# A change to a kernel

A Trainium2 kernel in raw Bass. Each change is traced through the code before it is run; then its result is given, and at the end why.

## The inputs

From the reference program:

~~~python
D_MODEL = 1024
BATCH = 1
SEQ = 256
DEPTH = 2
GRID_W = 64
CTX_LEN = 256
HEAD_DIM = 64
FOURIER_GROUPS = 4
FOURIER_GROUP_CH = 64
FOURIER_W = FOURIER_GROUPS * FOURIER_GROUP_CH
G_HEADS = 8
G_KV = 2
G_GROUP = G_HEADS // G_KV
W_HEADS = 4
W_KV = 2
W_GROUP = W_HEADS // W_KV
WINDOW = 128
Q_BLOCK = 128
N_BRANCH = 3
SPLIT_SIZES = (FOURIER_W,
               G_HEADS * HEAD_DIM, G_KV * HEAD_DIM, G_KV * HEAD_DIM,
               W_HEADS * HEAD_DIM, W_KV * HEAD_DIM, W_KV * HEAD_DIM,
               N_BRANCH * D_MODEL)
IN_W = sum(SPLIT_SIZES)
ROPE_THETA = 10000.0
N_EXPERTS = 16
CAPACITY_FACTOR = 2
EXPERT_FF = D_MODEL
EPS = 1e-6
NEG_INF = -1e30
DEPTH_2 = 1
CHUNK = 64
GLA_HEADS = 4
GLA_DK = 64
GLA_DV = 128
GLA_INNER = GLA_HEADS * GLA_DV
GLA_RANK = 16
GLA_GATE_NORM = 16.0
SSD_HEADS = 8
SSD_P = 64
SSD_N = 64
SSD_GROUPS = 2
SSD_INNER = SSD_HEADS * SSD_P
SSD_CONV_DIM = SSD_INNER + 2 * SSD_GROUPS * SSD_N
CONV_K = 3
D_MIX = GLA_INNER + SSD_INNER
def setup_inputs(seed=0):
    out = dict(first_inputs(seed))
    for name, value in second_inputs(seed + 1).items():
        if name != "x":
            out[name + "_2"] = value
    return out
def setup_inputs(seed=0):
    import zlib
    import numpy as np
    out = dict(_drawn_inputs(seed))
    spreads = {}
    factors = {'b_ada': 3.889,
     'norm1_g': 3.868,
     'q_norm_g': 8.0,
     'k_norm_g': 8.0,
     'sink': 8.0,
     'norm2_g': 2.735,
     'conv_b_2': 5.67,
     'gla_bg_f_2': 4.813,
     'gla_bg_b_2': 4.282,
     'd_skip_2': 4.48}
    for name, (base, spread) in spreads.items():
        noise = np.random.default_rng([zlib.crc32(name.encode()), seed]).standard_normal(out[name].shape)
        drawn = base * np.exp(spread * noise) if base else spread * noise
        out[name] = __import__('jax').numpy.asarray(drawn.astype(out[name].dtype))
    for name, factor in factors.items():
        out[name] = (out[name] * factor).astype(out[name].dtype)
    return out
~~~

## The kernel

This version passes the check below. Parts that the changes do not touch are left out, as marked.

~~~python
from contextlib import ExitStack
import numpy as np
import concourse.bass as bass
from concourse import mybir
F32 = mybir.dt.float32
ACT = mybir.ActivationFunctionType
ALU = mybir.AluOpType
AX = mybir.AxisListType.X
P = 128
D = 1024
KD = D // P
KH = KD // 2
SEQ = 256
TILES = 4
DEPTH = 2
# ... lines 16 to 31 left out
def constants():
    parts, at = [], 0
# ... lines 34 to 41 left out
    put("ident", np.eye(P))
# ... lines 43 to 80 left out
    def step(self, name, k=1):
# ... lines 82 to 94 left out
        before = self.holder.get(r)
# ... lines 96 to 104 left out
        self.turn.remove(r)
def stream_of(t):
    return t // 2
def build(nc: bass.Bass, A, out):
    with ExitStack() as ctx:
        def sb(name, *shape):
            return ctx.enter_context(nc.sbuf_tensor(name, [P, *shape], F32))
        class Sems:
            def __init__(self):
                self.made = {}
            def __call__(self, name):
                if name not in self.made:
                    self.made[name] = ctx.enter_context(nc.semaphore(name))
                return self.made[name]
        S = Sems()
        X = sb("x_tokens", TILES, D)
        ring = sb("weight_ring", RING, SLOT)
        const = sb("const", sum(n for _, n in CONST.values()))
        gate_rows = sb("gate_rows", 4, 512)
        row_tmp = gate_rows[:, 3, :]
        arena = sb("arena", 23552)
        vec_in = sb("vec_in", 4, P)
        vecs = sb("vecs", 4, P)
# ... lines 128 to 133 stand in the diff
        vec_rows = sb("vec_rows", 2, 3, KD)
        sinks = sb("sinks", 2, 4)
        small = sb("small", 176)
        banks = [ctx.enter_context(nc.psum_tensor(f"bank{i}", [P, 512], F32)) for i in range(2 * POOL)]
        pool_banks = {"D": banks[:POOL], "A": banks[POOL:]}
        def bank_of(pool, n):
            return pool_banks[pool][(n - 1) % POOL]
        def C(name, *dims):
            at, n = CONST[name]
            v = const[:, at:at + n]
            if len(dims) == 2:
                v = v.rearrange("p (a b) -> p a b", a=dims[0])
            return v
        def area(at, *dims):
            n = int(np.prod(dims))
            v = arena[:, at:at + n]
            if len(dims) == 2:
                v = v.rearrange("p (a b) -> p a b", a=dims[0])
            if len(dims) == 3:
                v = v.rearrange("p (a b c) -> p a b c", a=dims[0], b=dims[1])
            return v
        ident = C("ident")
# ... lines 156 to 207 left out
        for l in range(DEPTH):
# ... lines 209 to 211 left out
        for at, ap in ((0, A["norm_mix_pre_2"][0]), (8, A["norm_ffn_pre_2"][0]), (16, A["c_2"][0]), (24, A["c_ctx_2"]),
                       (32, A["b_mod_2"][0]), (80, A["conv_b_2"][0]), (86, A["gla_bg_f_2"][0]), (88, A["gla_bg_b_2"][0])):
# ... lines 214 to 217 left out
        for l in range(DEPTH):
# ... lines 219 to 234 left out
        block = ctx.enter_context(nc.Block())
# ... lines 236 to 246 left out
        def wide(r):
            return slot(r).rearrange("p (k n) -> p k n", n=D)
        def slot_view(r, width=512):
            return slot(r).rearrange("p (k n) -> p k n", n=width)
        EARLY_STEPS, LATE_STEPS = mod_steps()
        LAYERS = [
            dict(w_mod=A["w_ada"][0], b_mod=A["b_ada"], row=0),
            dict(w_mod=A["w_ada"][1], b_mod=A["b_ada"], row=1),
            dict(w_mod=A["w_mod_2"][0], b_mod=A["b_mod_2"], row=0),
# ... lines 256 to 272 left out
        cum_s = sb("ssd_prefix_sums", 514)
# ... lines 274 to 280 left out
        seg = (hT[:, 2:5, SEQ:512], hT[:, 5:8, SEQ:512])
# ... lines 282 to 318 left out
        rows2 = sb("gla_ssd_gains", 648)
# ... lines 320 to 339 left out
        def pe_block2(pe, T, next_slot, release, turn, turn_pair, bank, dense, broadcast_gate):
            due = T.step
            turn_pair(xnb)
            def rows_of(pool, r, c0, m, first=False):
                b = bank(pool)
                for k in range(KD):
                    if first and k % KH == 0:
# ... lines 347 to 397 left out
            def own_half(name, t, b, half):
                w = own_weights(name)
                for k in range(KH * half, KH * half + KH):
# ... lines 401 to 427 left out
            def row_out(h):
                for row in (h, 8 + h):
                    pe.wait_ge(S("freeA"), due("freeA"))
                    b = bank_of("A", T.n["freeA"])
                    pe.matmul(b[:, 0:258], ident[0:16, row:row + 1].to_broadcast([16, P]), cum_s[0:16, 0:258],
# ... lines 433 to 494 left out
            for g in range(2):
                for n in range(2):
                    q = 64 * g + 32 * n
                    b = bank("A")
                    pe.matmul(b[:, :], ident[q:q + 2, q:q + 1].to_broadcast([2, P]), gate_rows[q:q + 2, 2, :],
# ... lines 500 to 518 left out
            for c0 in range(0, D_FF, 512):
# ... lines 520 to 523 left out
                for blk in range(min(4, (D_FF - c0) // P)):
                    pe.wait_ge(S("freeD"), due("freeD"))
                    b = bank_of("D", T.n["freeD"])
                    for n, r in enumerate((rg, ru)):
                        for k in range(KD):
                            if c0 == 0 and blk == 0 and n == 0 and k % KH == 0:
# ... lines 530 to 559 left out
        def dve_block2(dve, T, modulate_stream):
# ... lines 561 to 570 left out
                dve.tensor_copy(x_raw[:, blk, :], b[:, 0:SEQ]).then_inc(S("freeD"), 1)
# ... lines 572 to 578 left out
                dve.tensor_scalar(xbc[:, blk, :], x_raw[:, blk, :], tap(1, 1), None, ALU.mult).then_inc(S("dve_step"), 1)
# ... lines 580 to 598 left out
            dve.tensor_scalar(dt_raw[0:16, :], b[0:16, 0:SEQ], dt_bias, None, ALU.add).then_inc(S("freeD"), 1)
# ... lines 600 to 607 left out
                dve.tensor_scalar(gates[:, n, :], b[:, 0:SEQ], vecs[:, 2, 86 + n:87 + n], None, ALU.add).then_inc(S("freeD"), 1)
# ... lines 609 to 615 left out
                dve.tensor_scalar(qc[:, blk, :], b[:, 0:SEQ], SCALE, None, ALU.mult).then_inc(S("freeD"), 1)
# ... lines 617 to 621 left out
            dve.tensor_scalar(a_rows[0:16, :], dt_rows[0:16, :], neg_a, None, ALU.mult).then_inc(S("dve_step"), 1)
# ... lines 623 to 626 left out
            dve.tensor_tensor_scan(lat[:, 1:257], a_rows[0:16, :], a_rows[0:16, :], 0.0, ALU.add, ALU.min).then_inc(S("dve_step"), 1)
            dve.wait_ge(S("dve_step"), due("dve_step"))
            dve.tensor_copy(decays[0:16, 0, :], lat[:, 1:257]).then_inc(S("dve_step"), 1)
# ... lines 630 to 633 left out
            dve.scalar_tensor_tensor(out=gates, in0=gates, scalar=0.0, in1=gate_tmp, op0=ALU.min, op1=ALU.subtract).then_inc(S("dve_step"), 1)
            dve.wait_ge(S("dve_step"), due("dve_step"))
            dve.tensor_scalar(gates, gates, 1.0 / 16.0, None, ALU.mult).then_inc(S("dve_step"), 1)
# ... lines 637 to 640 left out
                dve.tensor_tensor_scan(cum_g[:, 2 * n, 1:257], gates[:, n, :], gates[:, n, :], 0.0, ALU.add, ALU.min).then_inc(S("dve_step"), 1)
# ... lines 642 to 645 left out
                dve.tensor_copy(QD[:, blk, :], f[:, 1:257]).then_inc(S("dve_step"), 1)
# ... lines 647 to 658 left out
                dve.tensor_tensor(v[:, 0, :, :, 1, :], f1[:, :, :, 1, :], mf, ALU.subtract).then_inc(S("dve_step"), 1)
                dve.wait_ge(S("dve_step"), due("dve_step"))
                dve.tensor_tensor(v[:, 0, :, :, 0, :], mb, b0[:, :, :, 0, :], ALU.subtract).then_inc(S("dve_step"), 1)
                dve.wait_ge(S("dve_step"), due("dve_step"))
                dve.tensor_tensor(v[:, 1, :, :, 0, :], mf, f1[:, :, :, 0, :], ALU.subtract).then_inc(S("dve_step"), 1)
# ... lines 664 to 669 left out
                dve.tensor_tensor(v[:, 0], v[:, 0], qc, ALU.mult).then_inc(S("dve_step"), 1)
# ... lines 671 to 682 left out
                        dve.tensor_copy(att8[:, par, :], b[:, :]).then_inc(S("freeD"), 1)
# ... lines 684 to 689 left out
                        dve.tensor_tensor(dst, src, mask.unsqueeze(1).to_broadcast([P, 4, P]), ALU.mult).then_inc(S("freeD"), 1)
# ... lines 691 to 703 left out
                dve.tensor_tensor(QD[:, 2 * d:2 * d + 2, :], QD[:, 2 * d:2 * d + 2, :], qc, ALU.mult).then_inc(S("dve_step"), 1)
# ... lines 705 to 711 left out
                dve.tensor_tensor(bc_g[:, 0:4:3, :], tiles_[:, 0:4:3, :], C("after").unsqueeze(1).to_broadcast([P, 2, P]), ALU.mult).then_inc(S("dve_step"), 1)
# ... lines 713 to 716 left out
                dve.tensor_copy(bc_g[:, 1:3, :], tiles_[:, 1:3, :]).then_inc(S("freeD"), 1)
# ... lines 718 to 721 left out
            dve.tensor_copy(cols[:, 0:160], b[:, 0:160]).then_inc(S("freeD"), 1)
# ... lines 723 to 742 left out
                    dve.tensor_tensor(y, y, tmp, ALU.add).then_inc(S("dve_step"), 1)
# ... lines 744 to 748 left out
                dve.tensor_tensor(y, y, lev_tmp, ALU.add).then_inc(S("dve_step"), 1)
# ... lines 750 to 760 left out
                dve.tensor_scalar(iv[:, 0:n], sc[:, 0:n], 1.0 / width, EPS, ALU.mult, ALU.add).then_inc(S("dve_step"), 1)
# ... lines 762 to 764 left out
            def col(j, n):
                return cols[:, 80 * j + n:80 * j + n + 1]
            def head_weights(h):
                dve.wait_ge(S("seg_exp_ready"), due("seg_exp_ready"))
                w = W[:, h % 3, :]
                s = seg[h % 2]
                products = BC[:, h // 4, :]
                for out_, src, scalar, by in ((w[:, 0:128], s[:, 0, 0:128], col(0, h), products[:, 0:128]),
                                              (s[:, 1, 128:256], s[:, 1, 128:256], col(0, 8 + h), BC_back[:, h // 4, 0:128]),
                                              (w[:, 128:256], s[:, 0, 128:256], col(0, h), products[:, 128:256]),
                                              (w[:, 256:384], s[:, 2, 0:128], col(1, 8 + h), products[:, 256:384]),
                                              (w[:, 384:512], s[:, 1, 0:128], col(1, h), products[:, 384:512]),
                                              (s[:, 2, 128:256], s[:, 2, 128:256], col(1, 8 + h), BC_back[:, h // 4, 128:256])):
                    dve.scalar_tensor_tensor(out=out_, in0=src, scalar=scalar, in1=by, op0=ALU.mult, op1=ALU.mult).then_inc(S("dve_step"), 1)
# ... lines 779 to 788 left out
                dve.tensor_copy(o, b[:, :]).then_inc(S("freeD"), 1)
                dve.wait_ge(S("freeD"), due("freeD"))
                dve.tensor_tensor(prod2, o, o, ALU.mult).then_inc(S("dve_step"), 1)
                dve.wait_ge(S("dve_step"), due("dve_step"))
                dve.tensor_reduce(sc[:, 4 * t:4 * t + 4], prod2.rearrange("p (h v) -> p h v", h=4), AX, ALU.add).then_inc(S("dve_step"), 1)
# ... lines 794 to 802 left out
                dve.tensor_tensor(o3, o3, gla_gain.unsqueeze(1).to_broadcast([P, 4, P]), ALU.mult).then_inc(S("dve_step"), 1)
                dve.wait_ge(S("dve_step"), due("dve_step"))
                dve.tensor_tensor(o, o, silu_r[:, h - 2, :], ALU.mult).then_inc(S("dve_step"), 1)
# ... lines 806 to 810 left out
                dve.tensor_tensor(y, y, intra[:, :, own], ALU.add).then_inc(S("dve_step"), 1)
# ... lines 812 to 819 left out
                dve.tensor_tensor(o3, o3, bc(rs[:, 4 * g:4 * g + 4], P), ALU.mult).then_inc(S("dve_step"), 1)
# ... lines 821 to 834 left out
                dve.tensor_copy(oT2[:, k, :], b[:, 0:SEQ]).then_inc(S("freeD"), 1)
# ... lines 836 to 843 left out
                dve.tensor_scalar(iv[:, t:t + 1], c, 1.0 / D, iv[:, t:t + 1] if n else EPS, ALU.mult, ALU.add).then_inc(S("dve_step"), 1)
# ... lines 845 to 848 left out
                dve.tensor_tensor(Y[:, t, n * 512:n * 512 + 512], b[:, :], gate3_b[:, g, n * 512:n * 512 + 512], ALU.mult).then_inc(S("freeD"), 1)
# ... lines 850 to 887 left out
        def act_block2(act, T, square, root_tile, modulate_stream, log1p_exp_neg_abs):
# ... lines 889 to 930 left out
            for n, blk in enumerate((4, 5, 0, 1, 2, 3)):
                act.wait_ge(S("conv_ready"), due("conv_ready"))
                act.activation(xbc[:, blk, :], xbc[:, blk, :], ACT.Silu, bias=vecs[:, 2, 80 + blk:81 + blk]).then_inc(S("act_step"), 1)
# ... lines 934 to 958 left out
            def head_exp(h):
                if h > 1:
                    act.wait_ge(S("w_ready"), h - 1)
                s = seg[h % 2]
                act.wait_ge(S("fullA"), due("fullA"))
                b = bank_of("A", T.n["fullA"])
                act.activation(s[:, 0, :], b[:, 1:257], ACT.Relu, scale=-1.0, bias=cols[:, 16 + h:17 + h]).then_inc(S("act_step"), 1)
                act.wait_ge(S("act_step"), due("act_step"))
                act.activation(s[:, 1, 0:128], b[:, 129:257], ACT.Relu, scale=-1.0, bias=cols[:, 96 + h:97 + h]).then_inc(S("freeA"), 1)
# ... lines 968 to 970 left out
                act.activation(s[:, 1, 128:256], b[:, 0:128], ACT.Relu, bias=back_cols[:, h:h + 1]).then_inc(S("act_step"), 1)
                act.wait_ge(S("act_step"), due("act_step"))
                act.activation(s[:, 2, :], b[:, 0:256], ACT.Relu, bias=back_cols[:, 8 + h:9 + h]).then_inc(S("freeA"), 1)
# ... lines 974 to 1052 left out
                    act.wait_ge(S("out_ready_rows"), 2 * t + n + 1)
                    act.dma_start(out[0, t * P:t * P + P, n * 512:n * 512 + 512], X[:, t, n * 512:n * 512 + 512]).then_inc(S("out_stored"), 16)
            act.wait_ge(S("out_stored"), 64)
        rows2_loads = [(gla_gain, A["gla_norm_2"][0].partition_broadcast(P)), (ssd_gain, A["ssd_norm_2"][0].partition_broadcast(P)),
                       (skip_gain, A["d_skip_2"][0].partition_broadcast(P))]
        for at, d in ((0, "f"), (8, "b")):
            rows2_loads.append((small[at:at + 8, 100:101], A[f"dt_bias_{d}_2"][0].rearrange("(h a) -> h a", a=1)))
            rows2_loads.append((small[at:at + 8, 101:102], A[f"a_log_{d}_2"][0].rearrange("(h a) -> h a", a=1)))
        N_ROWS2 = len(rows2_loads)
        @block.tensor
        def _(pe):
            T = Tally()
            due = T.step
            def release(pool, units=1):
                for _ in range(units):
                    released.append(("full" + pool, T.n["free" + pool]))
            def release_half(mm, units):
                mm.then_inc(S("half_read"), 1)
                T.step("half_read")
                for _ in range(units):
                    released.append(("half_read", T.n["half_read"]))
            slots = Slots()
            def next_slot():
# ... lines 1076 to 1084 stand in the diff
                    pe.wait_ge(S(f"slot_landed{r0}"), due(f"slot_landed{r0}", 16))
                    r1 = next_slot()
                    pe.wait_ge(S(f"slot_landed{r1}"), due(f"slot_landed{r1}", 16))
                    for k in range(KH):
                        for half, r in ((0, r0), (1, r1)):
# ... lines 1090 to 1100 stand in the diff
                    for k in range(KD):
# ... lines 1102 to 1110 stand in the diff
            def turn_streams(src, tiles, strided=False):
                for k in range(KD):
                    pool = "DA"[k % 2]
                    pe.wait_ge(S("free" + pool), due("free" + pool))
                    b = bank_of(pool, T.n["free" + pool])
                    for t in tiles:
                        mm = turn(b[:, t * P:t * P + P], src[:, t, every8(k) if strided else slice(k * P, k * P + P)])
                        if t == tiles[-1]:
                            mm.then_inc(S("full" + pool), 1)
            def dense(pool, t, r, lhs, c0=0, c1=512, ks=KD, signal=None):
                pe.wait_ge(S("free" + pool), due("free" + pool))
                b = bank_of(pool, T.n["free" + pool])
                for k in range(ks):
                    mm = pe.matmul(b[:, 0:c1 - c0], lhs[:, k, t * P:t * P + P], slot_view(r)[:, k, c0:c1],
                                   start=(k == 0), stop=(k == ks - 1))
                mm.then_inc(S("full" + pool), 1)
                return mm
            def broadcast_gate(l, g, streams):
                for s in range(streams):
                    for n in range(2):
                        q = 64 * g + 32 * n
                        rows_ = slice(q, q + 2)
                        pe.wait_ge(S("freeD"), due("freeD"))
                        b = bank_of("D", T.n["freeD"])
                        pe.matmul(b[:, :], ident[rows_, q + s:q + s + 1].to_broadcast([2, P]), gate_rows[rows_, l, :],
# ... lines 1136 to 1272 left out
            def dense_half(b, t, r, lhs, half):
                for k in range(KH * half, KH * half + KH):
# ... lines 1275 to 1295 left out
            def spread_shifts():
                pe.wait_ge(S("shift_sums_ready"), due("shift_sums_ready"))
                b = bank("D")
                for s in range(2):
                    mm = pe.matmul(b[:, s * E:s * E + E], ident[0:2, s:s + 1].to_broadcast([2, P]), shift_sums, start=True, stop=True)
# ... lines 1301 to 1336 left out
            def broadcast_gate2(l, streams):
                for s in range(streams):
                    for n in range(2):
                        q = 64 + 32 * n
                        b = bank("A")
                        pe.matmul(b[:, :], ident[q:q + 2, q + s:q + s + 1].to_broadcast([2, P]), gate_rows[q:q + 2, l, :],
# ... lines 1343 to 1355 left out
            def attention(l, streams):
# ... lines 1357 to 1369 left out
                if -1 in LATE_STEPS[l]:
                    mod_step(*LATE_STEPS[l][-1])
# ... lines 1372 to 1378 left out
                for step, (s, t, grp) in enumerate(groups):
# ... lines 1380 to 1392 left out
                    turned = T.n["freeA"]
                    probs_turned_jobs[l, step] = turned
# ... lines 1395 to 1399 left out
                    pe.wait_ge(S("freeA"), POOL + turned)
# ... lines 1401 to 1409 left out
                    if step in LATE_STEPS[l]:
                        mod_step(*LATE_STEPS[l][step])
                return T.n["freeA"]
            def experts(l):
# ... lines 1414 to 1456 left out
                def gate_up_lone(e, half, b):
# ... lines 1458 to 1461 left out
                    for k in range(KH):
                        for n in range(2):
                            for c, r in ((64 * n, rg), (64 * n + 32, ru)):
                                mm = pe.matmul(b[c:c + R, :], xgT[1][:, KH * half + k, e, :], wide(r)[:, k, n * 512:n * 512 + 512],
                                               start=(half == 0 and k == 0), stop=(half == 1 and k == KH - 1))
# ... lines 1467 to 1471 left out
                def gate_up_both(e, half, banks_):
# ... lines 1473 to 1476 left out
                    for k in range(KH):
                        for n in range(2):
                            for c, r in ((0, rg), (64, ru)):
                                mm = pe.matmul(banks_[n][c:c + R, :], xgT[l][:, KH * half + k, e, 0:R], wide(r)[:, k, n * 512:n * 512 + 512],
                                               start=(half == 0 and k == 0), stop=(half == 1 and k == KH - 1))
                            if half == 1 and k == KH - 1:
# ... lines 1483 to 1493 left out
                def down(e):
# ... lines 1495 to 1497 left out
                    for half in range(2):
                        r = next_slot()
                        pe.wait_ge(S(f"slot_landed{r}"), due(f"slot_landed{r}", 16))
                        for k in range(KH):
                            for n in range(2):
                                mm = pe.matmul(b[64 * n:64 * n + R, :], hidT[:, KH * half + k, 0:R], wide(r)[:, k, n * 512:n * 512 + 512],
                                               start=(half == 0 and k == 0), stop=(half == 1 and k == KH - 1))
# ... lines 1505 to 1595 left out
                def broadcast_final_gain():
                    pe.wait_ge(S("final_gain_landed"), 2 * 16)
                    for q in (0, 32):
                        b = bank("A")
                        pe.matmul(b[:, :], ident[q:q + 2, q:q + 1].to_broadcast([2, P]), gate_rows[q:q + 2, 0, :],
# ... lines 1601 to 1608 left out
                late = bank("D")
                late_job = T.n["freeD"]
                pair = next_pair(0)
# ... lines 1612 to 1616 left out
                gate_up(0, 0, pair)
                for k in range(5, KD):
                    gather(l, last, k, late if k == 6 else bank("A"), "DA"[k % 2])
# ... lines 1620 to 1623 left out
                gate_up(0, 1, pair)
# ... lines 1625 to 1627 left out
                for e in range(E):
                    turned = next_bank()
                    if e + 1 < E:
                        pair = next_pair(e + 1)
                        gate_up(e + 1, 0, pair)
                    turn_hidden(e, turned)
                    if l == 0 and e == 0:
                        turn_picks(0, 0, "A")
                        turn_picks(0, 1, "A")
                        put_copied[0] = T.n["freeA"]
                        broadcast_gate2(0, 2)
                    if e + 1 < E:
                        gate_up(e + 1, 1, pair)
                    if e == 4:
                        pe.wait_ge(S("freeA"), POOL + put_copied[l])
                    if e % 4 == 0 and e:
                        pe.wait_ge(S("out_ready"), due("out_ready", 4))
                        scatter(e // 4 - 1)
                    if l and e == 6:
                        broadcast_final_gain()
                    down(e)
                    if l:
                        context_piece(e)
                pe.wait_ge(S("out_ready"), due("out_ready", 4))
                scatter(3)
                slots.drop(RING)
            pe.wait_ge(S("ident_landed"), 16)
            pe.wait_ge(S("vecs0_landed"), 16 * N_VEC0)
            pe.wait_ge(S("small_ready"), due("small_ready"))
# ... lines 1657 to 1674 stand in the diff
                experts(l)
            pe_block2(pe, T, next_slot, release, turn, turn_pair, bank, dense, broadcast_gate)
        @block.sync
        def _(sp):
            T = Tally()
            due = T.step
            slots = Slots()
            layer = [0]
            def load(*pieces):
                r, before = slots.take()
                if before is not None:
                    signal, jobs = released[before]
                    sp.wait_ge(S(signal), jobs)
                elif r >= RING:
                    signal, jobs = extra_free[layer[0], r]
                    sp.wait_ge(S(signal), jobs)
                for dst, src in pieces:
                    sp.dma_start(dst(r), src).then_inc(S(f"slot_landed{r}"), 16)
            def load_cols(w, c0, c1):
                wd = c1 - c0
                load((lambda r: slot_view(r)[:, :, 0:wd], big(w, c0, c1)))
            def load_mod_step(cur, turned):
                if cur:
                    w = LAYERS[cur[0]]["w_mod"][:, cur[1] * D:cur[1] * D + D].rearrange("(h k p) n -> h p k n", h=2, p=P)
                    for half in range(2):
                        load((lambda r: wide(r), w[half]))
# ... lines 1701 to 1704 left out
            for step in EARLY_STEPS:
                load_mod_step(*step)
            sp.wait_ge(S("gate_rows_clear"), 1)
            for l, L in enumerate(LAYERS):
                for g in range(2):
                    for n in range(2):
                        src = L["b_mod"][L["row"], (2 + 3 * g) * D + 512 * n:(2 + 3 * g) * D + 512 * n + 512]
                        q = 64 * g + 32 * n
                        sp.dma_start(gate_rows[q:q + 2, l, :], src.partition_broadcast(2)).then_inc(S("gate_bias_landed"), 16)
            for l in range(DEPTH):
# ... lines 1715 to 1722 left out
                for step in LATE_STEPS[l].values():
# ... lines 1724 to 1737 left out
                def load_gate_up(e):
                    for half in range(2):
                        for name in ("w_gate_e", "w_up_e"):
                            load((lambda r: wide(r), halves[name][e, half]))
                layer[0] = l
                slots.add(RING, 4)
                if l:
                    slots.lend(BORROWED, 5)
                slots.holder.pop(RING, None)
                load_gate_up(0)
                for e in range(E):
                    if e + 1 < E:
                        load_gate_up(e + 1)
                    for half in range(2):
                        load((lambda r: wide(r), halves["w_down_e"][e, half]))
                    if l and e == 2:
                        load_cols(A["w_in_2"][0], B_X, B_X + 512)
                    if l and e == 3:
                        load_outer()
                    if l and e == 4:
                        load_cols(A["w_in_2"][0], B_K, B_K + 256)
                    if l and e == 5:
# ... lines 1760 to 1765 stand in the diff
            due = T.step
            def norm(dst, tiles):
                for t in tiles:
                    dve.tensor_tensor_reduce(dst[:, t, :], X[:, t, :], X[:, t, :], 1.0, 0.0, ALU.mult, ALU.add,
                                             ss[:, t:t + 1]).then_inc(S("dve_step"), 1)
                    dve.wait_ge(S("dve_step"), due("dve_step"))
                n = len(tiles)
                dve.tensor_scalar(inv[:, 0:n], ss[:, 0:n], 1.0 / D, EPS, ALU.mult, ALU.add).then_inc(S("dve_step"), 1)
                dve.wait_ge(S("dve_step"), due("dve_step"))
                dve.reciprocal(inv[:, 0:n], inv[:, 0:n]).then_inc(S("inv_ready"), 1)
                dve.wait_ge(S("inv_ready"), due("inv_ready"))
                dve.wait_ge(S("rstd_ready"), due("rstd_ready"))
# ... lines 1778 to 1784 stand in the diff
                    b = bank_of("D", T.n["fullD"])
                    if cur == (0, 2):
                        dve.wait_ge(S("gate_bias_landed"), due("gate_bias_landed", 12 * 16))
                    q = 64 * (seg // 3 if seg % 3 == 2 else seg % 3)
                    g = gate_rows[q:q + 34, l if seg % 3 == 2 else 3, :]
                    if seg % 3 == 2:
                        dve.tensor_tensor(g, b[0:34, :], g, ALU.add).then_inc(S("dve_step"), 1)
                    else:
                        dve.tensor_copy(g, b[0:34, :]).then_inc(S("dve_step"), 1)
                    dve.wait_ge(S("dve_step"), due("dve_step"))
                    dve.tensor_tensor(g, b[64:98, :], g, ALU.add).then_inc(S("freeD"), 1)
                    dve.wait_ge(S("freeD"), due("freeD"))
                    if seg % 3 != 2:
                        dve.memset(flag, 0.0).then_inc(S("seg_row_ready"), 1)
# ... lines 1799 to 1811 stand in the diff
                        dve.wait_ge(S("dve_step"), due("dve_step"))
            def modulate(dst, which, streams):
                for k in range(0, KD, 2):
                    dve.wait_ge(S("fullD"), due("fullD"))
                    b = bank_of("D", T.n["fullD"])
                    for s in range(streams):
                        signal = "freeD" if s == streams - 1 else "dve_step"
                        dve.tensor_scalar(dst[:, k, s * SEQ:s * SEQ + SEQ], b[:, s * SEQ:s * SEQ + SEQ],
                                          mod_cols[:, which, 0, k, s:s + 1], mod_cols[:, which, 1, k, s:s + 1],
                                          ALU.mult, ALU.add).then_inc(S(signal), 1)
                        dve.wait_ge(S(signal), due(signal))
                    dve.memset(flag, 0.0).then_inc(S("hT_ready_dve"), 1)
                    dve.wait_ge(S("hT_ready_dve"), due("hT_ready_dve"))
            def heads_norm(l, own):
                dve.wait_ge(S(f"smalls_landed_{l}"), 16 * N_SMALL)
                spans = [(t, 0 if t in own else 8) for t in range(TILES)]
                for t, h0 in spans:
                    n = 10 - h0
                    z = Z[:, t, GQ + h0 * HD:GQ + 10 * HD]
                    sq = head_sq[:, 0:n * HD]
                    dve.tensor_tensor(sq, z, z, ALU.mult).then_inc(S("dve_step"), 1)
                    dve.wait_ge(S("dve_step"), due("dve_step"))
                    dve.tensor_reduce(head_ss[:, 10 * t + h0:10 * t + 10], sq.rearrange("p (h d) -> p h d", d=HD),
                                      AX, ALU.add).then_inc(S("dve_step"), 1)
                    dve.wait_ge(S("dve_step"), due("dve_step"))
                dve.tensor_scalar(head_inv, head_ss, 1.0 / HD, EPS, ALU.mult, ALU.add).then_inc(S("dve_step"), 1)
# ... lines 1838 to 1847 left out
                        dve.tensor_tensor(z3, z3, rs, ALU.mult).then_inc(S("dve_step"), 1)
                        dve.wait_ge(S("dve_step"), due("dve_step"))
                        dve.tensor_tensor(z3, z3, qk_gain[:, l, which, :].unsqueeze(1).to_broadcast([P, n, HD]), ALU.mult).then_inc(S("dve_step"), 1)
# ... lines 1851 to 1858 left out
                    dve.tensor_tensor(d, x, c, ALU.mult).then_inc(S("dve_step"), 1)
                    dve.wait_ge(S("dve_step"), due("dve_step"))
                dve.tensor_tensor(x0, tmp[0], tmp[1], ALU.subtract).then_inc(S("dve_step"), 1)
                dve.wait_ge(S("dve_step"), due("dve_step"))
                dve.tensor_tensor(x1, tmp[2], tmp[3], ALU.add).then_inc(S("dve_step"), 1)
# ... lines 1864 to 1867 left out
                dve.tensor_copy(qT[:, 0:4, t * P:t * P + P], b[:, :].rearrange("p (j i) -> p j i", i=P)).then_inc(S("freeD"), 1)
# ... lines 1869 to 1875 left out
            def attention(l, streams):
# ... lines 1877 to 1902 left out
                for step, (s, t, grp) in enumerate(groups):
# ... lines 1904 to 1913 left out
                    if step - 1 in LATE_STEPS[l]:
                        mod_step(*LATE_STEPS[l][step - 1])
# ... lines 1916 to 1919 left out
                if len(groups) - 1 in LATE_STEPS[l]:
                    mod_step(*LATE_STEPS[l][len(groups) - 1])
                dve.wait_ge(S("fullA"), probs_turned_jobs[l, len(groups) - 1])
            def mixer(l):
                own = range(TILES) if l == 0 else range(2)
                def take_z(u, tiles=(0, 2)):
                    for t in tiles:
# ... lines 1927 to 1933 left out
                        elif u:
# ... lines 1935 to 2105 left out
            def choose(s):
# ... lines 2107 to 2113 left out
                for _ in range(CAP // 8):
# ... lines 2115 to 2360 left out
                    take_last_scatter()
            dve.memset(small[:, :], 0.0).then_inc(S("dve_step"), 1)
            dve.wait_ge(S("dve_step"), due("dve_step"))
            dve.memset(w_router_pad[:, 2 * KD * E:], 0.0).then_inc(S("router_pad_clear"), 1)
            dve.wait_ge(S("router_pad_clear"), due("router_pad_clear"))
            for _ in range(POOL):
                dve.memset(flag, 0.0).then_inc(S("freeD"), 1)
                dve.wait_ge(S("freeD"), due("freeD"))
            dve.memset(gate_rows[:, :, :], 0.0).then_inc(S("gate_rows_clear"), 1)
            dve.wait_ge(S("gate_rows_clear"), due("gate_rows_clear"))
            dve.memset(ones, 1.0).then_inc(S("small_ready"), 1)
            dve.wait_ge(S("small_ready"), due("small_ready"))
            dve.memset(silu_pad[:, :], 0.0).then_inc(S("small_ready_a"), 1)
            dve.wait_ge(S("small_ready_a"), due("small_ready_a"))
            dve.wait_ge(S("fullD"), due("fullD"))
            b = bank_of("D", T.n["fullD"])
            dve.tensor_copy(vecs[:, 0, 0:VEC_ROWS[0]], b[:, 0:VEC_ROWS[0]]).then_inc(S("freeD"), 1)
            dve.wait_ge(S("freeD"), due("freeD"))
            dve.memset(flag, 0.0).then_inc(S("vecs0_ready"), 1)
            dve.wait_ge(S("vecs0_ready"), due("vecs0_ready"))
            for t in range(0, TILES, 2):
                dve.wait_ge(S("ctx_landed" if t else "x_landed"), 16)
                start_tile(t)
# ... lines 2384 to 2390 stand in the diff
                signal = "freeD" if v == 3 else "dve_step"
                dve.tensor_copy(vecs[:, v, 0:VEC_ROWS[v]], b[:, v * P:v * P + VEC_ROWS[v]]).then_inc(S(signal), 1)
                dve.wait_ge(S(signal), due(signal))
# ... lines 2394 to 2400 stand in the diff
                mixer(l)
                experts(l)
            dve_block2(dve, T, modulate_stream)
        @block.scalar
        def _(act):
            T = Tally()
            due = T.step
            def norm(n):
                act.wait_ge(S("inv_ready"), due("inv_ready"))
                act.activation(rstd[:, 0:n], inv[:, 0:n], ACT.Sqrt).then_inc(S("rstd_ready"), 1)
                act.wait_ge(S("rstd_ready"), due("rstd_ready"))
            def heads_norm():
                act.wait_ge(S("inv_ready"), due("inv_ready"))
                act.activation(head_rstd, head_inv, ACT.Sqrt).then_inc(S("rstd_ready"), 1)
                act.wait_ge(S("rstd_ready"), due("rstd_ready"))
            def modulate(dst, which, streams):
                for k in range(1, KD, 2):
                    act.wait_ge(S("fullA"), due("fullA"))
                    b = bank_of("A", T.n["fullA"])
                    for s in range(streams):
                        signal = "freeA" if s == streams - 1 else "act_step"
                        act.activation(dst[:, k, s * SEQ:s * SEQ + SEQ], b[:, s * SEQ:s * SEQ + SEQ], ACT.Identity,
                                       scale=mod_cols[:, which, 0, k, s:s + 1], bias=mod_cols[:, which, 1, k, s:s + 1]).then_inc(S(signal), 1)
# ... lines 2424 to 2426 left out
            def attention(l, streams):
                groups = [(t // 2, t, grp) for t in range(2 * streams) for grp in range(3)]
                def exponentiate(step, s, t, grp):
# ... lines 2430 to 2432 left out
                    for h in range(4):
                        signal = "exp_ready" if h == 3 and grp < 2 else "act_step"
                        act.activation(probs[:, h, 0:nk], probs[:, h, 0:nk], ACT.Exp, bias=neg[:, h:h + 1],
# ... lines 2436 to 2473 left out
            def mixer(l):
# ... lines 2475 to 2482 left out
                def take_z(u):
                    for t in range(1, TILES, 2):
# ... lines 2485 to 2491 left out
                        elif u:
# ... lines 2493 to 2543 left out
            def modulate_stream(which, s, dst, odd=1):
                for i in range(2):
                    act.wait_ge(S("fullA"), due("fullA"))
                    b = bank_of("A", T.n["fullA"])
                    for j in range(2):
# ... lines 2549 to 2551 left out
                        act.activation(dst[:, k, at:at + SEQ], b[:, j * SEQ:j * SEQ + SEQ], ACT.Identity,
                                       scale=mod_cols[:, which, 0, k, s:s + 1], bias=mod_cols[:, which, 1, k, s:s + 1]).then_inc(S(signal), 1)
# ... lines 2554 to 2561 left out
            def log1p_exp_neg_abs(dst, src):
# ... lines 2563 to 2566 left out
                act.activation(dst, dst, ACT.Ln, bias=ones[0:dst.shape[0], :]).then_inc(S("act_step"), 1)
# ... lines 2568 to 2585 left out
            def modulate_tokens(l, s):
                for i in (1, 3):
                    act.wait_ge(S("fullA"), due("fullA"))
                    b = bank_of("A", T.n["fullA"])
                    for j in range(2):
                        k = 4 * (i // 2) + 1 + 2 * j
                        signal = "freeA" if j else "act_step"
                        act.activation(h2T[l][s][:, k, :], b[:, j * SEQ:j * SEQ + SEQ], ACT.Identity,
                                       scale=mod_cols[:, 2 * l + 1, 0, k, s:s + 1], bias=zero).then_inc(S(signal), 1)
# ... lines 2595 to 2601 left out
            def take_gathered(l, s, ks):
                for k in ks:
                    act.wait_ge(S("fullA"), due("fullA"))
                    b = bank_of("A", T.n["fullA"])
                    act.activation(xgT[l][:, k, :, CAP * s:CAP * s + CAP], b[:, :].rearrange("p (e c) -> p e c", c=CAP),
                                   ACT.Identity, scale=mod_cols[:, 2 * l + 1, 0, k, s:s + 1], bias=mod_cols[:, 2 * l + 1, 1, k, s:s + 1]).then_inc(S("freeA"), 1)
                    act.wait_ge(S("freeA"), due("freeA"))
            def experts(l):
# ... lines 2610 to 2617 left out
                def scale_rows(s):
                    for t in (2 * s, 2 * s + 1):
                        act.activation(xn2[:, t, :], X[:, t, :], ACT.Identity, scale=rstd[:, t:t + 1], bias=zero).then_inc(S("gather_rows_ready"), 1)
# ... lines 2621 to 2664 left out
                def context_takes(e):
# ... lines 2666 to 2679 left out
                    if e == 3:
                        act.wait_ge(S("block2_rows_landed"), 16 * N_ROWS2)
                        b = take_bank()
                        act.activation(dt_raw_c[0:16, :], b[0:16, 0:SEQ], ACT.Identity, bias=dt_bias).then_inc(S("act_step"), 1)
# ... lines 2684 to 2689 left out
                    if e == 4:
                        for blk in range(2):
                            context_copy(kc_c[:, blk, :], take_bank()[:, 0:SEQ])
                        for d in range(2):
                            b = take_bank()
                            for blk in range(2):
                                n = 2 * d + blk
                                signal = "freeA" if blk else "act_step"
                                act.activation(gates_c[:, n, :], b[:, blk * SEQ:blk * SEQ + SEQ], ACT.Identity,
                                               bias=vecs[:, 2, 86 + n:87 + n]).then_inc(S(signal), 1)
# ... lines 2700 to 2705 left out
                    if e == 5:
# ... lines 2707 to 2709 left out
                        for blk in range(6):
                            act.activation(xbc_c[:, blk, :], xbc_c[:, blk, :], ACT.Silu, bias=vecs[:, 2, 80 + blk:81 + blk]).then_inc(S("act_step"), 1)
# ... lines 2712 to 2799 left out
            for _ in range(POOL):
# ... lines 2801 to 2823 left out
            for l in range(DEPTH):
# ... lines 2825 to 2845 left out
~~~

## The check

Each version is built for the chip and then run in the instruction-level simulator with its race detector on. The run must end, and the outputs must be finite and agree with the reference within bounds. A version can fail by a data race, a semaphore race, a deadlock, NaN or inf, wrong values, a read of memory that it has not written, or a refusal by the build. The simulator fills memory that was never written with NaN and refuses most reads of bytes that still belong to an earlier tile.

## Change 1, to the kernel above

~~~diff
--- before.py
+++ after.py
@@ -128,6 +128,7 @@
         silu_pad = sb("silu_c", 78)
         silu_c = silu_pad[:, 0:48].rearrange("p (l k s) -> p l k s", l=3, k=KD)
         mod_cols = sb("mod_cols", 3 * 2, 2, KD, 2)
+        mod_turned = sb("mod_turned", 2, 2, KD)
         w_router_pad = sb("w_router", 2 * KD * E + E)
         w_router = w_router_pad[:, 0:2 * KD * E].rearrange("p (l k e) -> p l k e", l=2, k=KD)
         qk_gain = sb("qk_gain", 2, 2, HD)
@@ -1076,9 +1077,10 @@
                 return slots.take()[0]
             def turn(dst, src):
                 return pe.transpose(dst, src, ident[0:src.shape[0], 0:src.shape[0]])
-            def mod_step(cur, turned):
+            def mod_step(cur, turned, late=True):
                 if cur:
                     l, seg = cur
+                    by_partition = late and seg % 3 != 2 and not (l < DEPTH and seg > 2)
                     pe.wait_ge(S("freeD"), due("freeD"))
                     b = bank_of("D", T.n["freeD"])
                     r0 = next_slot()
@@ -1090,11 +1092,14 @@
                             for n in range(2):
                                 at = 64 * half + 32 * n
                                 col = 2 * (KD * l + KH * half + k)
-                                mm = pe.matmul(b[at:at + 32, :], silu_pad[:, col:col + 32], wide(r)[:, k, n * 512:n * 512 + 512],
+                                row = wide(r)[:, k, n * 512:n * 512 + 512]
+                                if by_partition:
+                                    row = wide(r)[:, k, :].rearrange("q (k p) -> q p k", p=P)[:, 64 * n:64 * n + 64, :]
+                                mm = pe.matmul(b[at:at + 32, :], silu_pad[:, col:col + 32], row,
                                                start=(k == 0), stop=(k == KH - 1))
                     mm.then_inc(S("fullD"), 1)
                     release("D", 2)
-                if turned:
+                if turned and not late:
                     pe.wait_ge(S("seg_row_ready"), due("seg_row_ready"))
                     pe.wait_ge(S("freeD"), due("freeD"))
                     b = bank_of("D", T.n["freeD"])
@@ -1102,9 +1107,7 @@
                         for n in range(2):
                             base = 64 * (turned[1] % 3)
                             q, pair = slice(base, base + 34), slice(base + 32 * n, base + 32 * n + 2)
-                            if turned[0] < DEPTH and turned[1] > 2:
-                                mm = pe.matmul(b[64 * n:64 * n + 64, 2 * k:2 * k + 2], row_tmp[q, k:512:KD], ident[q, pair], start=True, stop=True)
-                            elif k // KH == n:
+                            if k // KH == n:
                                 at = (k % KH) * P
                                 mm = pe.matmul(b[:, 2 * k:2 * k + 2], row_tmp[q, at:at + P], ident[q, pair], start=True, stop=True)
                     mm.then_inc(S("fullD"), 1)
@@ -1657,18 +1660,18 @@
             b = bank("D")
             turn(b[:, 0:VEC_ROWS[0]], vec_in[0:VEC_ROWS[0], 0, :]).then_inc(S("fullD"), 1)
             pe.wait_ge(S("silu_c_ready"), due("silu_c_ready", 2))
-            mod_step(*EARLY_STEPS[0])
+            mod_step(*EARLY_STEPS[0], late=False)
             pe.wait_ge(S("vecs_landed"), 16 * (N_VEC - N_VEC0))
             b = bank("D")
             for v in range(1, 4):
                 mm = turn(b[:, v * P:v * P + VEC_ROWS[v]], vec_in[0:VEC_ROWS[v], v, :])
             mm.then_inc(S("fullD"), 1)
-            mod_step(*EARLY_STEPS[1])
+            mod_step(*EARLY_STEPS[1], late=False)
             turn_half(xn, 0, "A", 1)
             pe.wait_ge(S("silu_c_ready"), due("silu_c_ready", 4))
-            mod_step(*EARLY_STEPS[2])
+            mod_step(*EARLY_STEPS[2], late=False)
             turn_half(xn, 1, "A", 1)
-            mod_step(*EARLY_STEPS[3])
+            mod_step(*EARLY_STEPS[3], late=False)
             pe.wait_ge(S("router_pad_clear"), 1)
             for l in range(DEPTH):
                 mixer(l)
@@ -1760,6 +1763,20 @@
                         load_cols(A["w_in_2"][0], B_V, B_V + 512)
                 slots.drop(RING)
             load_block2(sp, load, load_cols, load_outer, T)
+        @block.gpsimd
+        def _(pool):
+            rows_ready = 2
+            for l in range(DEPTH):
+                for _, turned in LATE_STEPS[l].values():
+                    if turned:
+                        rows_ready += 1
+                        at = turned[1] % 3
+                        pool.wait_ge(S("seg_row_ready"), rows_ready)
+                        for n in range(2):
+                            for s in range(2):
+                                q = 64 * at + 32 * n + s
+                                pool.dma_start(mod_turned[64 * n:64 * n + 64, at, s, :],
+                                               row_tmp[q:q + 1, :].rearrange("o (p k) -> o p k", k=KD)).then_inc(S("row_turned"), 16)
         @block.vector
         def _(dve):
             T = Tally()
@@ -1778,7 +1795,7 @@
                 for t in tiles:
                     dve.tensor_scalar(dst[:, t, :], X[:, t, :], rstd[:, t:t + 1], None, ALU.mult).then_inc(S("xn_ready"), 1)
                     dve.wait_ge(S("xn_ready"), due("xn_ready"))
-            def mod_step(cur, turned):
+            def mod_step(cur, turned, late=True):
                 if cur:
                     l, seg = cur
                     dve.wait_ge(S("fullD"), due("fullD"))
@@ -1799,13 +1816,18 @@
                         dve.wait_ge(S("seg_row_ready"), due("seg_row_ready"))
                 if turned:
                     l, seg = turned
-                    dve.wait_ge(S("fullD"), due("fullD"))
-                    b = bank_of("D", T.n["fullD"])
                     col = mod_cols[:, 2 * l + seg // 3, 1 - seg % 3, :, :]
                     by_row = l < DEPTH and seg > 2
                     bias = (vec_rows[:, l, seg - 2, :] if by_row else vecs[:, l, 32 + 8 * seg:40 + 8 * seg]).unsqueeze(2).to_broadcast([P, KD, 2])
-                    dve.tensor_tensor(col, b[:, 0:16].rearrange("p (k s) -> p k s", s=2), bias, ALU.add).then_inc(S("freeD"), 1)
-                    dve.wait_ge(S("freeD"), due("freeD"))
+                    if late:
+                        dve.wait_ge(S("row_turned"), due("row_turned", 4 * 16))
+                        dve.tensor_tensor(col, mod_turned[:, seg % 3, :, :].rearrange("p s k -> p k s"), bias, ALU.add).then_inc(S("dve_step"), 1)
+                        dve.wait_ge(S("dve_step"), due("dve_step"))
+                    else:
+                        dve.wait_ge(S("fullD"), due("fullD"))
+                        b = bank_of("D", T.n["fullD"])
+                        dve.tensor_tensor(col, b[:, 0:16].rearrange("p (k s) -> p k s", s=2), bias, ALU.add).then_inc(S("freeD"), 1)
+                        dve.wait_ge(S("freeD"), due("freeD"))
                     if seg % 3 == 1:
                         gain = (vec_rows[:, l, 0, :] if by_row else vecs[:, l, 8 * (seg // 3):8 * (seg // 3) + 8]).unsqueeze(2).to_broadcast([P, KD, 2])
                         dve.scalar_tensor_tensor(out=col, in0=col, scalar=1.0, in1=gain, op0=ALU.add, op1=ALU.mult).then_inc(S("dve_step"), 1)
@@ -2384,7 +2406,7 @@
                 start_tile(t + 1)
                 finish_tile(t)
                 finish_tile(t + 1)
-            mod_step(*EARLY_STEPS[0])
+            mod_step(*EARLY_STEPS[0], late=False)
             dve.wait_ge(S("fullD"), due("fullD"))
             b = bank_of("D", T.n["fullD"])
             for v in range(1, 4):
@@ -2394,7 +2416,7 @@
             dve.memset(flag, 0.0).then_inc(S("vecs_ready"), 1)
             dve.wait_ge(S("vecs_ready"), due("vecs_ready"))
             for step in EARLY_STEPS[1:]:
-                mod_step(*step)
+                mod_step(*step, late=False)
             dve.memset(flag, 0.0).then_inc(S("mod_cols_ready"), 1)
             dve.wait_ge(S("mod_cols_ready"), due("mod_cols_ready"))
             for l in range(DEPTH):
~~~

### Trace

1. Hunks in order.
 - `mod_turned`: a new SBUF buffer, [128, 2, 2, 8] F32, 128 bytes per partition.
 - PE `mod_step`: gains `late=True`. Late segments 0 and 1, and the non-gate ones of layer 2, get a permuted moving operand. The turning matmuls run only when not late, and their strided arm is gone.
 - PE prologue: four early calls pass `late=False`.
 - New gpsimd block: per late `turned`, a wait on `seg_row_ready`, then four DMAs from `row_tmp` into `mod_turned`, each adding 16 to `row_turned`.
 - DVE `mod_step`: a late `turned` waits `row_turned` and adds the bias from `mod_turned`, with no PSUM bank. The early calls pass `late=False`.

2. Does the new buffer fit and get written before it is read? It adds 128 bytes per partition; no space sum is done here. Index `at` is 0 or 1 for the segments that are turned (`seg % 3 != 2`), within its first size 2. Per `at`, the four DMAs cover n = 0, 1 (partitions 0 to 63 and 64 to 127) and s = 0, 1, eight elements each: all 128 × 16 values that DVE reads. Coverage is complete once all four have landed.

3. Does the permutation put channels in the right partitions? For `by_partition`, `"q (k p) -> q p k"` with p = 128, cut at `64 * n:64 * n + 64`, puts channel 128k + p at row position 8(p − 64n) + k. The moving operand has 64 × 8 = 512 columns, one bank's worth. The DMA's `"o (p k) -> o p k"` puts position 8i + k in partition 64n + i, column k: channel 128k + p lands at [p, k], matching `vecs[:, l, 32 + 8 * seg:40 + 8 * seg]`. For l < 2 and seg > 2 the row stays unpermuted, so partition 64n + i gets channel 512n + 8i + k. That is what the removed `row_tmp[q, k:512:KD]` gave, and it matches `vec_rows`. Values agree.

4. Are the source rows right? The matmul's `at = 64 * half + 32 * n`; DVE sums `b[0:34]` and `b[64:98]` into `gate_rows[q:q + 34, 3, :]`, so rows q + 32n + s hold stream s, half n. The DMA's `q = 64 * at + 32 * n + s` selects exactly these.

5. Do the bank counts still agree? Late turns drop a `freeD` wait and `fullD` increment on PE, and a `fullD` wait and `freeD` increment on DVE, in the same place. Both tallies move together. PE also loses its wait on `seg_row_ready`; its reader of `row_tmp` went with it, and the pool's wait takes over.

6. Are the DMAs legal? They go SBUF to SBUF in one dtype from the GpSimd queue, and the destination's partitions are dim 0. The source has shape [1, 64, 8] against a destination of [64, 8]; counts are equal at 512. Whether the builder wants equal ranks is not shown, and no finding rests on it.

7. Can the pool read `row_tmp` before it is written? DVE's second write into g, the add, raises `freeD`, is waited for, and only then does `dve.memset(flag, 0.0)` raise `seg_row_ready`. The pool starts at `rows_ready = 2` and waits for 3 at its first late turn, which fits two early turned rows; `mod_steps()` itself is left out. Closed by that wait, given that count.

8. Now the wait on `row_turned`: `due("row_turned", 4 * 16)` gives 64, 128, 192 and so on, on one semaphore for every turn. Can increments of turn j + 1 arrive before DVE has passed the wait for turn j? DVE's `mod_step(cur, turned)` runs `cur` first, and its end raises `seg_row_ready` when `seg % 3 != 2`. Only then does it wait for `turned`.

9. Run a pair in which the current segment is 4 and the turned one is 3. This pairing is an inference, because `mod_steps()` is not printed. It fits the code: `cur` and `turned` are separate arguments, PE did the new row's matmuls before turning the old one, and `row_tmp` has separate bases 0 and 64 for `seg % 3` of 0 and 1, which allow two rows to be pending.
 - Call segment 3's row number j. `seg_row_ready` = j lets the pool issue its four DMAs, worth 64.
 - DVE handles segment 4 and raises `seg_row_ready` to j + 1. It has not yet waited for segment 3's 64.
 - The pool has no wait on `row_turned`. Its next `pool.wait_ge(S("seg_row_ready"), rows_ready)` is met and four more DMAs add to the same semaphore.
 - DVE now waits for the first set's total, while up to 128 can be arriving from both sets.

10. Does one queue close this? All eight DMAs come from the pool, but the Trainium skill's DMA page says that DMAs through the same engine are not ordered in completion and that nothing orders the 16 engines among themselves. It describes this very case: two DMAs in flight on one semaphore can fill a wait meant for the first, and each in-flight slot should have its own semaphore. Three and a half DMAs of segment 3 plus early engine increments of segment 4 can reach the threshold. Then `mod_turned[:, 0]` is read while one of its writes is pending. The separate `at` slots protect the bytes of the two sets from each other, but not the count.

11. Does time close it? Segment 3's DMAs usually land while segment 4's matmuls run, so values are likely right in a run. No instruction makes that an order: neither pool nor DVE waits for the first set before issuing, or enabling, the second.

12. Remaining places. Overwriting `row_tmp`: the next row at the same base comes after DVE's wait for the previous one in the pipelined order, so this is sound apart from the count. Reuse of `mod_turned[:, at]`: DVE waits on `dve_step` after reading and before a later `seg_row_ready`. The loop over `LATE_STEPS[l].values()` uses the dict order that the sync loader already uses.

13. Weighing: arithmetic, banks and coverage hold. The one fault is the cumulative wait on `row_turned`, which the DMAs of two turns can meet. The race it opens on `mod_turned` follows from that wait, so the semaphore race comes first. The doubt is the unprinted step list: if no late non-gate `cur` comes between an earlier row and its turn, the overlap vanishes. The forecast is a semaphore race.

Verdict before the run: it fails with a semaphore race (chance of passing: 33 in 100).

### Result

The version failed with a semaphore race.

~~~text
SemaphoreRace: DVE (I-7106) waits for semaphore $169 row_turned >= 64, which can be met by Pool (I-6649) (incremented it to 16), Pool (I-6650) (incremented it to 32), Pool (I-6651) (incremented it to 48), Pool (I-6652) (incremented it to 64) and also by Pool (I-6654) (incremented it to 80), Pool (I-6655) (incremented it to 96), Pool (I-6656) (incremented it to 112), Pool (I-6657) (incremented it to 128): on hardware the wait may pass after either.
~~~

## Trying a fix

Steps 8 to 10 found this fault. DVE I-7106 waits for `row_turned` >= 64, counting Pool I-6649 to I-6652 (16 to 64). I-6654 to I-6657 (80 to 128), the next turned row, raise the same semaphore unordered. Each `at` slot needs its own count.

~~~diff
--- before.py
+++ after.py
@@ -1777,5 +1777,5 @@
                                 q = 64 * at + 32 * n + s
                                 pool.dma_start(mod_turned[64 * n:64 * n + 64, at, s, :],
-                                               row_tmp[q:q + 1, :].rearrange("o (p k) -> o p k", k=KD)).then_inc(S("row_turned"), 16)
+                                               row_tmp[q:q + 1, :].rearrange("o (p k) -> o p k", k=KD)).then_inc(S(f"row_turned{at}"), 16)
         @block.vector
         def _(dve):
@@ -1821,5 +1821,5 @@
                     bias = (vec_rows[:, l, seg - 2, :] if by_row else vecs[:, l, 32 + 8 * seg:40 + 8 * seg]).unsqueeze(2).to_broadcast([P, KD, 2])
                     if late:
-                        dve.wait_ge(S("row_turned"), due("row_turned", 4 * 16))
+                        dve.wait_ge(S(f"row_turned{seg % 3}"), due(f"row_turned{seg % 3}", 4 * 16))
                         dve.tensor_tensor(col, mod_turned[:, seg % 3, :, :].rearrange("p s k -> p k s"), bias, ALU.add).then_inc(S("dve_step"), 1)
                         dve.wait_ge(S("dve_step"), due("dve_step"))
~~~

Each slot now counts only its own four DMAs. The next DMAs into that slot wait for a `seg_row_ready` that DVE likely raises after its wait for the previous set, so their increments are ordered. One semaphore more is needed. The main risk is a hidden second fault: late shift columns no longer end in `freeD`, and a left-out reader of `mod_cols` may have relied on that. A pass is likelier than not. Chance of passing: 84 in 100.

The patched version passed the check.

The pass confirms that one count per `at` closes the reported race. The forecast's risk for late readers of `mod_cols` did not show in the simulator; the patched version was not run on a chip. The patch cures the fault: it separates the counts and adds no wait, so two turned rows may still be in flight. It gives up one more semaphore. The forecast's order between sets of one slot is a guess at left-out lines, marked "likely", and the pass agrees with it.

## Why change 1 failed

A wait for at least a count is sound when each increment that it did not count is ordered after the wait, or after the increments that it counted. The Trainium skill's DMA page gives the reason: the engines finish independently, so each set in flight needs its own semaphore. Before the change, PE turned the row by matmuls and DVE waited on `fullD`, raised by one engine in program order.

A run on the chip could go wrong: the same page reports that two DMAs in flight on one semaphore let a wait pass early, with stale data read on trn2. For this kernel that is not run; if its wait passed early, DVE could read part of `mod_turned` before it landed.

The trace in hindsight. The deciding steps are 8 to 10. Step 9 rests on the left-out `mod_steps()`; it said so. The message settles that two sets can overlap, but not that the segments are 3 and 4. Step 7's start at 2 also leans on that list.

Step 10's "Three and a half DMAs of segment 3 plus early engine increments" is sound arithmetic: 56 + 8 = 64. The doubt in step 6 about DMA ranks is settled for the build, since the patched version keeps those operands. Step 12's "sound apart from the count" agrees with the pass, which changed nothing but the count.

To carry over. When a change adds DMAs that count on one semaphore, check whether the issuing queue can start the next set before the consumer has passed its wait for the previous one; if so, give each set in flight its own semaphore, or add a wait that orders the next set after the consumer's wait or after the landing of the previous set.
